# A change to a kernel

A Trainium2 kernel in raw Bass. Each change is traced through the code before it is run; then its result is given, and at the end why.

## The inputs

From the reference program:

~~~python
D_MODEL = 1024
BATCH = 1
SEQ = 256
DEPTH = 2
N_HEADS = 16
HEAD_DIM = D_MODEL // N_HEADS
MOBA_BLOCK = 256
MOBA_TOPK = 3
Q_CHUNK = 32
ROPE_THETA = 10000.0
RWKV_HEAD = 64
RWKV_HEADS = D_MODEL // RWKV_HEAD
DECAY_LORA = 64
AAA_LORA = 64
GATE_LORA = 128
LNX_EPS = 64e-5
D_FF = ((8 * D_MODEL // 3 + 127) // 128) * 128
CONV_WIDTH = 3
N_MIXERS = 2
N_ATTN_LAYERS = (DEPTH + N_MIXERS - 1) // N_MIXERS
N_RWKV_LAYERS = DEPTH // N_MIXERS
RMS_EPS = 1e-6
_first_inputs = first_inputs
_narrow_inputs = first_inputs
CHUNK = 64
Q_BLOCK = 128
MEM_LEN = 256
ROPE_THETA_2 = 500000.0
LN_EPS = 1e-5
DEEPNORM_ALPHA = (2.0 * DEPTH) ** 0.25
DEEPNORM_BETA = (8.0 * DEPTH) ** -0.25
DIFF_HEADS = 8
DIFF_HEAD_DIM = 64
DIFF_ROPE_DIM = DIFF_HEAD_DIM // 4
MLA_HEADS = 8
MLA_Q_RANK = 256
MLA_KV_RANK = 256
MLA_ROPE_DIM = 32
MLA_NOPE_DIM = 96
MLA_V_DIM = 128
IDX_HEADS = 16
IDX_DIM = 64
IDX_ROPE_DIM = IDX_DIM // 4
IDX_TOPK_MAX = 256
MEM_HEADS = 4
N_GROUPS = 4
EXPERTS_PER_GROUP = 4
def setup_inputs(seed=0):
    out = dict(first_inputs(seed))
    for name, value in second_inputs(seed + 1).items():
        if name != "x":
            out[name + "_2"] = value
    return out
def setup_inputs(seed=0):
    import zlib
    import numpy as np
    out = dict(_drawn_inputs(seed))
    spreads = {}
    factors = {'a_lambda_2': 8.0,
     'a_subln_g_2': 8.0,
     'b_q_norm_g_2': 8.0,
     'b_kv_norm_g_2': 8.0,
     'moe_b_group_2': 8.0,
     'moe_b_expert_2': 8.0}
    for name, (base, spread) in spreads.items():
        noise = np.random.default_rng([zlib.crc32(name.encode()), seed]).standard_normal(out[name].shape)
        drawn = base * np.exp(spread * noise) if base else spread * noise
        out[name] = jnp.asarray(drawn.astype(out[name].dtype))
    for name, factor in factors.items():
        out[name] = (out[name] * factor).astype(out[name].dtype)
    return out
~~~

## The kernel

This version passes the check below. Parts that the changes do not touch are left out, as marked.

~~~python
import math
from collections import namedtuple
from contextlib import ExitStack, contextmanager
import numpy as np
import concourse.bass as bass
from concourse import mybir
F32 = mybir.dt.float32
F32R = mybir.dt.float32r
I32 = mybir.dt.int32
ALU = mybir.AluOpType
ACT = mybir.ActivationFunctionType
AX = mybir.AxisListType.X
P = 128
SEQ = 256
D = 1024
T = SEQ // P
KD = D // P
# ... lines 18 to 29 left out
CHUNK = 64
NCH = SEQ // CHUNK
HEADS, HD = 16, 64
# ... lines 33 to 58 left out
    def up(self, step=1, runs=1):
        self.count += step * runs
        return self.sem
    def at(self, n):
        return self.base + n
def build_program(nc, d, out):
    with ExitStack() as ctx:
# ... lines 66 to 74 left out
        cos0, sin0 = sb("cos0", [P, T, HD]), sb("sin0", [P, T, HD])
# ... lines 76 to 80 left out
        bonus = sb("bonus", [P, NCH, KD])
# ... lines 82 to 103 left out
        def blk(i):
            return span(i, i + 1)
        def fill(pe, n, b=7):
            wide = ident[:].rearrange("p (o f) -> p o f", o=1).broadcast_to([P, 2, P])
            for _ in range(n):
                pe.matmul(bank(b)[:, 0:2 * P].rearrange("p (o f) -> p o f", o=2), ident[:], wide, start=True, stop=True, skip_group_check=True)
        def tok(i):
            return blk(i).rearrange("p (t f) -> p t f", t=T)
        def fm(i):
            return blk(i).rearrange("p (k s) -> p k s", k=KD)
# ... lines 114 to 124 left out
        def link(eng, name, ins, step=1):
# ... lines 126 to 189 left out
            link(dve, "dve_step", dve.scalar_tensor_tensor(x, x, scale, product, ALU.mult, ALU.add))
# ... lines 191 to 196 left out
                    link(dve, "dve_step", dve.tensor_tensor(h[:, t, :], h[:, t, :], rows[:, 0, :], ALU.mult))
# ... lines 198 to 200 left out
                        link(dve, "dve_step", dve.tensor_tensor(h[:, t, :], h[:, t, :], rows[:, 1, :], ALU.add))
# ... lines 202 to 224 left out
                link(dve, "dve_step", dve.tensor_tensor(ms, mean, mean, ALU.mult))
# ... lines 226 to 401 left out
        def rope(dve, x, heads, dh, at, rot, cos, sin, tmp):
# ... lines 403 to 406 left out
            def wide(c):
                return c.rearrange("p (o f) -> p o f", o=1).broadcast_to([P, heads, c.shape[-1]])
            dve.tensor_tensor(a, v, wide(cos), ALU.mult)
            dve.tensor_tensor(b[:, :, 0:half], v[:, :, half:rot], wide(sin[:, 0:half]), ALU.mult)
            link(dve, "dve_step", dve.tensor_tensor(b[:, :, half:rot], v[:, :, 0:half], wide(sin[:, half:rot]), ALU.mult))
# ... lines 412 to 504 left out
        def project(units, dest=None, src=None, rotary=None, residual=None, row_src=(), loads_due=None, norm=None):
            src = xT if src is None else src
            j0 = next_unit(units)
            with split_operands(BUFS, COLS) as (xs, ws), new_block() as block:
# ... lines 509 to 540 left out
                def load_rows(sp):
                    for i, r in enumerate(row_src):
                        sp.dma_start(rows[:, i, :], r.rearrange("(o f) -> o f", o=1).broadcast_to([P, D])).then_inc(rows_in.up(16), 16)
# ... lines 544 to 695 left out
                                link(dve, "dve_step", dve.tensor_scalar(rs[:, b, :], rs[:, b, :], nlam[:], None, ALU.mult))
# ... lines 697 to 746 left out
        tables = blk(2)
        inv = tables[:, 0:24]
        lam = tables[:, 64:64 + 4 * HD].rearrange("p (a f) -> p a f", a=4)
# ... lines 750 to 752 left out
        lsum, lexp, lprod = stat[:, 4:6], stat[:, 6:8], tables[:, 1024:1024 + 2 * HD].rearrange("p (a f) -> p a f", a=2)
# ... lines 754 to 763 left out
            def step(ins):
                link(dve, "dve_step", ins)
# ... lines 766 to 815 left out
        def ffn_stage(n_units, layer, norm, row_src=(), ahead=()):
# ... lines 817 to 820 left out
            with ExitStack() as space:
# ... lines 822 to 824 left out
                act_out = blk(0)[:, 0:1024].rearrange("p (b f s) -> p b f s", b=2, f=2)
                conv = blk(0)[:, 1024:2048].rearrange("p (b f s) -> p b f s", b=2, f=2)
# ... lines 827 to 838 left out
                with new_block() as block:
# ... lines 840 to 879 left out
                    def _(act):
# ... lines 881 to 891 left out
                        for n, r in enumerate(row_src):
                            act.dma_start(rows[:, n, :], r.rearrange("(o f) -> o f", o=1).broadcast_to([P, D])).then_inc(rows_in.up(16), 16)
# ... lines 894 to 966 left out
        def first_attention():
            project(6, norm=split_norm("rms", col("norm_mix", 0, KD), z=tok(0), first=True), dest=lambda u, t: tok(u // 2)[:, t, (u % 2) * COLS:(u % 2 + 1) * COLS],
                    rotary=lambda u: (8, HD, 0, HD, cos0, sin0, blk(3)) if u < 4 else None)
# ... lines 970 to 972 left out
            attention(HEADS, lambda m, t: [fm(3)[hs(m), m // 2, t * P:(t + 1) * P]], lambda m: [fm(4)[hs(m), m // 2, :]],
                      lambda m, kt: tok(2)[:, kt, m * HD:(m + 1) * HD], HD, lambda m, t: tok(5)[:, t, m * HD:(m + 1) * HD],
                      HD ** -0.5, True, (blk(6), blk(7)), halves=True)
            project(2, residual=1.0, norm=from_rows(tok(5)))
        def rwkv():
            BKs = span(3, 5).rearrange("p (m c w s) -> p m c w s", m=KD, c=NCH, w=2)
            UV = span(6, 8).rearrange("p (c g m v) -> p c g m v", c=NCH, g=2, m=KD)
# ... lines 980 to 987 left out
            ARs = [tails[i].rearrange("p (m c w s) -> p m c w s", m=KD, c=NCH // 2, w=2) for i in (3, 0)]
# ... lines 989 to 1004 left out
            def half(g):
                return slice(64 * g, 64 * g + 64)
            def by_chunk(x):
                return x.rearrange("p m (c s) -> p m c s", c=NCH)
# ... lines 1009 to 1011 left out
            with new_block() as block:
# ... lines 1013 to 1019 left out
                def _(dve):
                    def step(ins):
                        link(dve, "dve_step", ins)
                    link(dve, "dve_step", dve.tensor_tensor(xx[:, :, 1:SEQ], xT[:, :, 0:SEQ - 1], xT[:, :, 1:SEQ], ALU.subtract))
                    link(dve, "dve_step", dve.tensor_scalar(xx[:, :, 0:1], xT[:, :, 0:1], -1.0, None, ALU.mult))
# ... lines 1025 to 1077 left out
                    dve.tensor_copy(bonus[:].rearrange("p c m -> p (c m)"), bank(4)[:, 0:NCH * KD])
                @block.tensor
                def _(pe):
# ... lines 1081 to 1091 left out
                    def up(n, wo, hid):
                        for f in range(4):
                            pe.wait_ge(evac.sem, evac.at(n + f - 3))
                            for m in range(2):
                                c = (2 * f + m) * P
                                last = pe.matmul(bank((n + f) % 4)[:, m * SEQ:(m + 1) * SEQ], wo[:, c:c + P], hid, start=True, stop=True)
                            last.then_inc(mm.up(), 1)
# ... lines 1099 to 1119 left out
                    pe.wait_ge(g2_in.sem, g2_in.at(16))
                    up(G_OUT, g2, hg)
                    pe.wait_ge(mix_ready[3].sem, mix_ready[3].at(KD))
                    for u in range(2):
                        by_features(1 + u, "k", K_OUT + 2 * u)
                    pe.wait_ge(mix_ready[4].sem, mix_ready[4].at(KD))
                    by_features(3, "r", R_OUT)
                    pe.wait_ge(c_in.sem, c_in.at(64))
                    pe.wait_ge(sq.sem, sq.at(1))
                    for m in range(KD):
                        last = pe.matmul(bank(4)[0:HEADS, 0:SEQ], heads16[:, m, :], xT[:, m, :], start=(m == 0), stop=(m == KD - 1))
                    last.then_inc(ss_mm.up(), 1)
                    by_features(4, "r", R_OUT + 2)
                    pe.wait_ge(inv_ready.sem, inv_ready.at(1))
                    for m in range(KD):
                        last = pe.matmul(bank(4 + m // 2)[:, (m % 2) * SEQ:(m % 2 + 1) * SEQ], spread[:, m, :], rin, start=True, stop=True)
                        if m % 2:
                            last.then_inc(wide_mm.up(), 1)
                    pe.wait_ge(mix_ready[5].sem, mix_ready[5].at(KD))
                    by_tokens(5, "v", V_OUT)
                    pe.wait_ge(rk_ready.sem, rk_ready.at(1))
                    pe.wait_ge(wide_used.sem, wide_used.at(1))
                    for c in range(NCH):
                        for m in range(KD):
                            for g in range(2):
                                last = pe.matmul(bank(4)[half(1 - g), c * KD + m:c * KD + m + 1], xT[half(g), m, c * CHUNK:(c + 1) * CHUNK], pair[half(g), g:g + 1], start=True, stop=True)
                    last.then_inc(bonus_mm.up(), 1)
                    by_tokens(6, "v", V_OUT + 2)
                stream(block, 6)
                @block.scalar
                def _(act):
                    act.dma_start(g2, d["w_lora"][:, 4096:5120]).then_inc(g2_in.up(16), 16)
                    for o, x in ((reset, d["reset"]), (heads16, d["heads16"]), (spread, d["spread"]), (pair, d["pair"])):
                        act.dma_start(o, x).then_inc(c_in.up(16), 16)
                    act.dma_start(gm, d["gmask"]).then_inc(masks_in.up(16), 16)
                    act.dma_start(lmask, d["lmask"]).then_inc(masks_in.up(16), 16)
                    def product(n):
                        act.wait_ge(mm.sem, mm.at(n + 1))
                        return bank(n % 4)
                    for n, hid, rank, fn in ((W_HID, hw, 64, ACT.Tanh), (A_HID, ha, 64, ACT.Copy), (G_HID, hg, 128, ACT.Sigmoid)):
                        act.activation(hid, product(n)[0:rank, 0:SEQ], fn).then_inc(evac.up(), 1)
                    for n, dst, bias in ((W_OUT, sgm, "w0"), (A_OUT, ax, "a0")):
                        for f in range(4):
                            src = product(n + f)
                            for m in range(2):
                                k = 2 * f + m
                                ins = act.activation(dst[:, k, :], src[:, m * SEQ:(m + 1) * SEQ], ACT.Sigmoid, bias=col(bias, k))
                            ins.then_inc(evac.up(), 1)
                    def copy_features(dst, n, f):
                        act.copy(dst[:, 2 * f:2 * f + 2, :], product(n + f).rearrange("p (m s) -> p m s", m=2)).then_inc(evac.up(), 1)
                    def copy_values(u):
                        for t in range(T):
                            src = product(V_OUT + 2 * u + t)
                            for part in range(2):
                                x = src[half(part), :].rearrange("p (m g v) -> p m g v", m=4, g=2)
                                for g in range(2):
                                    ins = act.copy(UV[half(1 - g), 2 * t + part, g, 4 * u:4 * u + 4, :], x[:, :, g, :])
                            ins.then_inc(evac.up(), 1)
                    for f in range(4):
                        copy_features(gT, G_OUT, f)
                    for f in range(4):
                        copy_features(kx, K_OUT, f)
                    act.wait_ge(kk_raw.sem, kk_raw.at(KD))
                    act.activation(xT[:], kk, ACT.Square).then_inc(sq.up(), 1)
                    for f in range(2):
                        copy_features(rx, R_OUT, f)
                    act.wait_ge(ss_mm.sem, ss_mm.at(1))
                    act.activation(root, bank(4)[0:HEADS, 0:SEQ], ACT.Sqrt).then_inc(nrm.up(), 1)
                    act.wait_ge(kx_ready.sem, kx_ready.at(1))
                    act.activation(scratch, cum, ACT.Exp, scale=DECAY).then_inc(exp_ready.up(), 1)
                    act.wait_ge(diff_ready.sem, diff_ready.at(1))
                    act.wait_ge(exp_ready.sem, exp_ready.at(1))
                    act.activation(cum, cum, ACT.Exp, scale=-DECAY).then_inc(exp_ready.up(), 1)
                    act.activation(sgm, sgm, ACT.Exp, scale=DECAY).then_inc(exp_ready.up(), 1)
                    for f in range(2, 4):
                        copy_features(rx, R_OUT, f)
                    copy_values(0)
                    act.wait_ge(exp_used.sem, exp_used.at(4))
                    for g in range(2):
                        act.copy(BKs[half(g), :, :, 1 - g, :], by_chunk(kx)[half(g)])
# ... lines 1200 to 1206 stand in the diff
            XF = spare[:, 1536:2048].rearrange("p (m s) -> p m s", m=KD)
            ST = mask.rearrange("p t s -> p (t s)").rearrange("p (m v) -> p m v", m=KD)
            gms = [gm, rows[:, 0, 512:640]]
            lnx = [rows[:, i, 0:512] for i in range(2)]
            POWERS = 5
            GROUP = KD // 2
            VY, NT_BANK, X_BANK, M_BANK, STEP_BANK = 0, 2, 4, 6, 7
            def BK(m, c):
                return BKs[:, m, c, :, :].rearrange("p w s -> p (w s)")
            def AR(m, c):
                return ARs[c // 2][:, m, c % 2, :, :].rearrange("p w s -> p (w s)")
            def before(c, g):
                return G[c % 2][:, g, :, half(g)]
            def pairs(q):
                return slice(GROUP * q, GROUP * (q + 1))
            def by_pair(x):
                return x.rearrange("p (m s) -> p m s", m=KD)
            def heads_of(q):
                return [(m, m % GROUP, g) for m in range(GROUP * q, GROUP * (q + 1)) for g in range(2)]
            ALL = heads_of(0) + heads_of(1)
            def nt_out(q):
                return bank(NT_BANK + q).rearrange("p (m w s) -> p m w s", m=GROUP, w=2)
            def x_out(q):
                return bank(X_BANK + q)[:, 0:GROUP * 64].rearrange("p (m s) -> p m s", m=GROUP)
            with new_block() as block:
                c_in = sig("small_loaded")
                n = {x: sig(x) for x in ("bk_turned", "bk_copied", "g_ready", "g_masked", "m_ready", "an_begun", "x_begun",
                                         "values_done", "rhs_ready", "rhs_copied0", "rhs_copied1", "u_ready", "u_copied", "y_ready",
                                         "state_ready", "state_updated", "y_copied", "z_ready", "z_turned", "z_gated", "masks_made")}
                powers_ready, powers_copied, x_ready, x_added = ([sig(x + str(q)) for q in range(2)] for x in ("powers_ready", "powers_copied", "x_ready", "x_added"))
                def wait(eng, name, count):
                    eng.wait_ge(n[name].sem, n[name].at(count))
                @block.sync
                def _(sp):
                    for i, x in enumerate((d["lnx_w"], d["lnx_b"])):
                        by_half = x.rearrange("(o m g v) -> o g m v", o=1, m=KD, g=2)
                        for g in range(2):
                            sp.dma_start(by_pair(lnx[i])[half(1 - g)], by_half[:, g].broadcast_to([64, KD, HD])).then_inc(c_in.up(16), 16)
                @block.tensor
                def _(pe):
                    def products(c):
                        for q in range(2):
                            if c:
                                pe.wait_ge(x_added[q].sem, x_added[q].at(POWERS * c))
                        for q in range(2):
                            for m, i, g in heads_of(q):
                                last = pe.matmul(bank(NT_BANK + 2 * g + q)[:, i * P:(i + 1) * P], BK(m, c)[half(g)], AR(m, c)[half(g)], start=True, stop=True)
                            last.then_inc(n["g_ready"].up(), 1)
                            if q == 0:
                                if c >= 3:
                                    wait(pe, "z_gated", c - 2)
                                for m, i, g in ALL:
                                    last = pe.matmul(bank(M_BANK)[half(g), m * 64:(m + 1) * 64], ARs[c // 2][half(g), m, c % 2, g, :], BKs[half(g), m, c, g, :], start=True, stop=True)
                                last.then_inc(n["m_ready"].up(), 1)
                    def operands(c, j, m, g):
                        n = NT[j % 2][half(g), m]
                        return n[:, 0, :], n[:, 1, :] if j else before(c, g)[half(g), m, :]
                    def power(c, j, q):
                        if j == 0:
                            wait(pe, "an_begun", 2 * c + q + 1)
                            wait(pe, "g_masked", 4 * c + 2 * q + 2)
                        else:
                            pe.wait_ge(powers_copied[q].sem, powers_copied[q].at(POWERS * c + j))
                        if j < POWERS:
                            for m in range(GROUP * q, GROUP * (q + 1)):
                                for w in range(2 if j < POWERS - 1 else 1):
                                    for g in range(2):
                                        x = operands(c, j, m, g)
                                        last = pe.matmul(nt_out(q)[half(g), m % GROUP, w, :], x[1 - w], x[w], start=True, stop=True)
                            last.then_inc(powers_ready[q].up(), 1)
                        if j:
                            if j == 1:
                                wait(pe, "x_begun", 2 * c + q + 1)
                            else:
                                pe.wait_ge(x_added[q].sem, x_added[q].at(POWERS * c + j - 1))
                            for m, i, g in heads_of(q):
                                last = pe.matmul(x_out(q)[half(g), i, :], NT[j % 2][half(g), m, 0, :], X[j % 2][half(g), m, :], start=True, stop=True)
                            last.then_inc(x_ready[q].up(), 1)
                    def values(c):
                        if c:
                            wait(pe, "y_copied", 2 * c)
                        for m in range(KD):
                            for g in range(2):
                                last = pe.matmul(bank(VY + g)[:, m * 64:(m + 1) * 64], G[c % 2][half(1 - g), g, m, :], UV[half(1 - g), c, g, m, :],
                                                 start=(m == 0), stop=False, skip_group_check=True)
                        last.then_inc((n["values_done"] if c else n["rhs_ready"]).up(), 1)
                    def z_turn(c):
                        wait(pe, "z_ready", c + 1)
                        for m, i, g in ALL:
                            last = pe.matmul(bank(M_BANK)[half(g), m * CHUNK:(m + 1) * CHUNK], Z[half(1 - g), m * HD:(m + 1) * HD], ident[half(1 - g), half(1 - g)], start=True, stop=True)
# ... lines 1297 to 1304 left out
                    for c in range(NCH):
                        ahead = c + 1 < NCH
# ... lines 1307 to 1310 left out
                        if c:
                            wait(pe, "state_updated", c)
                            wait(pe, "values_done", c)
# ... lines 1314 to 1316 left out
                        if ahead:
                            wait(pe, "bk_copied", 2 * c + 2)
                            products(c + 1)
                        for g in range(2):
                            wait(pe, f"rhs_copied{g}", c + 1)
# ... lines 1322 to 1327 left out
                        wait(pe, "u_copied", 2 * c + 2)
                        for m, i, g in ALL:
                            last = pe.matmul(bank(VY + g)[half(1 - g), m * 64:(m + 1) * 64], G[c % 2][half(g), g, m, half(1 - g)], UV[half(g), c, g, m, :],
                                             start=False, stop=(m == KD - 1), skip_group_check=True)
                        last.then_inc(n["y_ready"].up(), 1)
                        if ahead:
                            for m, i, g in ALL:
                                last = pe.matmul(bank(STEP_BANK)[half(g), m * 64:(m + 1) * 64], BKt[:, m, half(g)], UV[:, c, g, m, :], start=True, stop=True)
# ... lines 1336 to 1339 left out
                        if c:
                            z_turn(c - 1)
                        if ahead:
                            for j in range(2, POWERS):
                                for q in range(2):
                                    power(c + 1, j, q)
                            values(c + 1)
                            for q in range(2):
                                power(c + 1, POWERS, q)
                    wait(pe, "z_gated", NCH - 1)
                    z_turn(NCH - 1)
                @block.scalar
                def _(act):
                    def copy_powers(c, j, q):
                        if c == NCH:
                            return
                        act.wait_ge(powers_ready[q].sem, powers_ready[q].at(POWERS * c + j + 1))
                        w = slice(0, 2) if j < POWERS - 1 else slice(0, 1)
                        act.copy(NT[(j + 1) % 2][:, pairs(q), w, :], nt_out(q)[:, :, w, :]).then_inc(powers_copied[q].up(), 1)
                    act.wait_ge(masks_in.sem, masks_in.count)
                    for f in range(2):
                        ins = act.copy(gms[1][:, half(1 - f)], gm[:, half(f)])
                    ins.then_inc(n["masks_made"].up(), 1)
                    for j in range(POWERS):
                        for q in range(2):
                            copy_powers(0, j, q)
                    for c in range(NCH):
                        for f in range(2 if c + 1 < NCH else 0):
                            wait(act, "bk_turned", 2 * c + f + 1)
                            act.copy(BKt[:, 4 * f:4 * f + 4, :], bank(NT_BANK + f).rearrange("p (m s) -> p m s", m=4)).then_inc(n["bk_copied"].up(), 1)
                        wait(act, "rhs_ready", c + 1)
                        act.copy(R[half(0)], by_pair(bank(VY)[0:64, :])).then_inc(n["rhs_copied0"].up(), 1)
                        wait(act, "u_ready", c + 1)
                        for g in range(2):
                            act.copy(UV[half(g), c, g, :, :], by_pair(bank(STEP_BANK)[half(g), :])).then_inc(n["u_copied"].up(), 1)
                        copy_powers(c + 1, 0, 0)
                        wait(act, "y_ready", c + 1)
                        if c:
                            wait(act, "z_ready", c)
                        for g in range(2):
                            act.copy(by_pair(Y)[half(1 - g)], by_pair(bank(VY + g)[half(1 - g), :])).then_inc(n["y_copied"].up(), 1)
                        copy_powers(c + 1, 0, 1)
                        copy_powers(c + 1, 1, 0)
                        copy_powers(c + 1, 1, 1)
                        act.wait_ge(sig("centred").sem, sig("centred").at(c + 1))
                        act.activation(W1, Y, ACT.Square).then_inc(sig("squares_ready").up(), 1)
                        copy_powers(c + 1, 2, 0)
                        copy_powers(c + 1, 2, 1)
                        copy_powers(c + 1, 3, 0)
                        copy_powers(c + 1, 3, 1)
                        act.wait_ge(sig("mean_square").sem, sig("mean_square").at(c + 1))
                        act.activation(stat[:, 32:40], stat[:, 16:24], ACT.Sqrt).then_inc(sig("row_root").up(), 1)
                        copy_powers(c + 1, 4, 0)
                        copy_powers(c + 1, 4, 1)
                @block.vector
                def _(dve):
                    def step(ins):
                        link(dve, "dve_step", ins)
                    def by_head(s):
                        return s.rearrange("p (a o) -> p a o", o=1).broadcast_to([P, KD, HD])
                    sm = stat[:, 0:8]
                    wide_g = [x.rearrange("p (o s) -> p o s", o=1).broadcast_to([P, 4, P]) for x in gms]
                    wide_l = lmask.rearrange("p (o s) -> p o s", o=1).broadcast_to([P, GROUP, CHUNK])
                    wide_i = [ident[:, half(g)].rearrange("p (o s) -> p o s", o=1).broadcast_to([P, GROUP, CHUNK]) for g in range(2)]
                    def begin(c):
                        for q in range(2):
                            wait(dve, "g_ready", 2 * c + q + 1)
                            for g in range(2):
                                dve.tensor_tensor(G[c % 2][:, g, pairs(q), :], bank(NT_BANK + 2 * g + q).rearrange("p (m s) -> p m s", m=GROUP), wide_g[g], ALU.mult).then_inc(n["g_masked"].up(), 1)
                            if q == 0:
                                wait(dve, "m_ready", c + 1)
                            dve.tensor_tensor(NT[0][:, pairs(q), 0, :], by_pair(bank(M_BANK))[:, pairs(q), :], wide_l, ALU.mult).then_inc(n["an_begun"].up(), 1)
                        for q in range(2):
                            wait(dve, "g_masked", 4 * c + 2 * q + 2)
                            for g in range(2):
                                ins = dve.tensor_tensor(X[1][half(g), pairs(q), :], before(c, g)[half(g), pairs(q), :], wide_i[g][half(g)], ALU.add)
                            ins.then_inc(n["x_begun"].up(), 1)
                    def add_x(c, j, q):
                        if c == NCH:
                            return
# ... lines 1420 to 1425 stand in the diff
                    dve.wait_ge(masks_in.sem, masks_in.count)
                    wait(dve, "masks_made", 1)
                    begin(0)
                    for j in range(1, POWERS + 1):
                        for q in range(2):
                            add_x(0, j, q)
                    dve.wait_ge(c_in.sem, c_in.at(64))
                    for c in range(NCH):
                        wait(dve, "rhs_ready", c + 1)
                        dve.tensor_copy(R[half(1)], by_pair(bank(VY + 1)[half(1), :])).then_inc(n["rhs_copied1"].up(), 1)
                        if c + 1 < NCH:
                            begin(c + 1)
                            wait(dve, "state_ready", c + 1)
                            new = by_pair(bank(STEP_BANK))
                            decay = pc[:, :, c:c + 1].broadcast_to([P, KD, HD])
# ... lines 1441 to 1446 stand in the diff
                        step(dve.tensor_scalar(sm, sm, 1.0 / HD, None, ALU.mult))
                        add_x(c + 1, 1, 1)
                        dve.tensor_tensor(by_pair(Y), by_pair(Y), by_head(sm), ALU.subtract).then_inc(sig("centred").up(), 1)
                        if c:
                            gate(c - 1)
                        add_x(c + 1, 2, 0)
                        add_x(c + 1, 2, 1)
                        dve.wait_ge(sig("squares_ready").sem, sig("squares_ready").at(c + 1))
                        step(dve.tensor_reduce(sm, by_pair(W1), AX, ALU.add))
# ... lines 1456 to 1476 stand in the diff
        def ln_cols(i):
            return col("ln_g", i * KD, KD), col("ln_b", i * KD, KD)
        def memory_kv():
            project_features(None, memK, act_aside=tables_act, dve_aside=tables_dve, norm=from_rows(tok(1)))
            project(2, dest=lambda u, t: memV[:, t, u * COLS:(u + 1) * COLS], norm=from_rows(tok(1)))
        def differential():
            project(6, dest=lambda u, t: tok(2 + u // 2)[:, t, (u % 2) * COLS:(u % 2 + 1) * COLS],
                    rotary=lambda u: (8, HD, 0, DIFF_ROPE, cosd, sind, blk(5)) if u < 4 else None)
            transpose_all([(tok(2), fm(6)), (tok(3), fm(7))])
            def hs(m):
                return slice(64 * (m % 2), 64 * (m % 2) + 64)
            o = tok(5)
            attention(16, lambda m, t: [fm(6)[hs(m), m // 2, t * P:(t + 1) * P]], lambda m: [fm(7)[hs(m), m // 2, :]],
                      lambda m, kt: tok(4)[:, kt, (m // 2) * P:(m // 2 + 1) * P], P, lambda m, t: o[:, t, (m // 2) * P:(m // 2 + 1) * P],
                      HD ** -0.5, True, (blk(8), blk(9)), diff=True, halves=True)
            with new_block() as block:
                sq, ms, root = sig("squares_ready"), sig("mean_square"), sig("row_root")
                o3 = blk(5).rearrange("p (a f) -> p a f", f=P)
                @block.tensor
                def _(pe):
                    fill(pe, 14)
                @block.scalar
                def _(act):
                    act.activation(blk(2), blk(5), ACT.Square).then_inc(sq.up(), 1)
                    act.wait_ge(ms.sem, ms.at(1))
                    act.activation(stat[:, 16:32], stat[:, 0:16], ACT.Sqrt).then_inc(root.up(), 1)
                @block.vector
                def _(dve):
                    dve.wait_ge(sq.sem, sq.at(1))
                    link(dve, "dve_step", dve.tensor_reduce(stat[:, 0:16], blk(2).rearrange("p (a f) -> p a f", f=P), AX, ALU.add))
                    dve.tensor_scalar(stat[:, 0:16], stat[:, 0:16], 1.0 / P, LN_EPS, ALU.mult, ALU.add).then_inc(ms.up(), 1)
                    link(dve, "dve_step", dve.tensor_scalar(stat[:, 48:49], col("subln", 0), 1.0 - LAMBDA_INIT, None, ALU.mult))
                    dve.wait_ge(root.sem, root.at(1))
                    link(dve, "dve_step", dve.reciprocal(stat[:, 32:48], stat[:, 16:32]))
                    link(dve, "dve_step", dve.tensor_tensor(o3, o3, stat[:, 32:48].rearrange("p (a o) -> p a o", o=1).broadcast_to([P, 16, P]), ALU.mult))
            project(2, residual=ALPHA, row_src=(d["ln_g"][0], d["ln_b"][0]), norm=from_rows(o, stat[:, 48:49]))
        def cross_attention(layer):
            project_features(xT, fm(2), norm=split_norm("ln", *ln_cols(3 * layer)))
            o = tok(3)
            attention(4, lambda m, t: [fm(2)[:, 2 * m + i, t * P:(t + 1) * P] for i in range(2)], lambda m: [memK[:, 2 * m + i, :] for i in range(2)],
                      lambda m, kt: memV[:, kt, m * 256:(m + 1) * 256], 256, lambda m, t: o[:, t, m * 256:(m + 1) * 256],
                      256 ** -0.5, False, (blk(4), blk(5)))
            project(2, residual=ALPHA, row_src=(d["ln_g"][3 * layer + 1], d["ln_b"][3 * layer + 1]), norm=from_rows(o))
        def mixture(layer, gain, shift, store=None):
            row_src = (d["ln_g"][3 * layer + 2], d["ln_b"][3 * layer + 2])
            scale_bias, unscaled[:] = list(unscaled) + [True], []
            own_norm = Norm("ln", gain, shift, h, False)
            close_part()
            close_part()
            space = ExitStack()
            opened[0] += 1
            w = space.enter_context(nc.sbuf_tensor(f"routing{layer}", [P, BLK], F32))[:]
            put, *parts_h = [space.enter_context(nc.sbuf_tensor(f"{x}{layer}", [P, BLK], F32R))[:] for x in ("places", "token_h", "token_l")]
            parts_h = [x.rearrange("p (t f) -> p t f", t=T) for x in parts_h]
            split_rows = space.enter_context(nc.sbuf_tensor(f"expert_rows{layer}", [P, BLK], F32R))[:]
            wide = space.enter_context(nc.sbuf_tensor(f"expert_inputs{layer}", [P, 2 * BLK], F32))[:]
            lg, key = w[:, 0:40].rearrange("p (t n) -> p t n", t=T), w[:, 40:48].rearrange("p (t n) -> p t n", t=T)
            gsel, es = w[:, 48:56].rearrange("p (t n) -> p t n", t=T), w[:, 56:64].rearrange("p (t n) -> p t n", t=T)
            eg = w[:, 64:96].rearrange("p (t e g) -> p t e g", t=T, e=4)
            oh1, oh2 = w[:, 96:104].rearrange("p (t n) -> p t n", t=T), w[:, 104:112].rearrange("p (t n) -> p t n", t=T)
            es2, gexp = w[:, 112:120].rearrange("p (t n) -> p t n", t=T), w[:, 120:128].rearrange("p (t n) -> p t n", t=T)
            gmx, kmx, m1, m2 = w[:, 128:130], w[:, 130:132], w[:, 132:134], w[:, 134:136]
            gsum, dm, de, den = w[:, 136:138], w[:, 138:140], w[:, 140:142], w[:, 142:144]
            w1, w2, tmp = w[:, 144:146], w[:, 146:148], w[:, 148:156].rearrange("p (t n) -> p t n", t=T)
            comb = stat[:, 64:96].rearrange("p (t g e) -> p t g e", t=T, g=4)
            bias, rank = w[:, 192:212], w[:, 212:216]
            sel, place = w[:, 224:256].rearrange("p (t g e) -> p t g e", t=T, g=4), w[:, 256:288]
            tri, ones, slot_no = w[:, 512:512 + P], w[:, 640:640 + P], w[:, 768:768 + SLOTS_E]
            hids = w[:, 1024:1152].rearrange("p (f s) -> p f s", f=2)
            put_w = blk(2)
            xs = [wide[:, b * BLK:(b + 1) * BLK].rearrange("p (k s) -> p k s", k=KD) for b in range(2)]
            y_high, y_low, sw = split_rows[:, 0:512], split_rows[:, 512:1024], split_rows[:, 1024:2048].rearrange("p (e s) -> p e s", e=4)
            sg, hid_tok, slot_weight = w[:, 1152:1408], w[:, 1408:1664], w[:, 1664:1680]
            QUAD = 4 * SLOTS_E
            UQ = EU // N_GROUPS
            QUARTERS = [(t, c) for t in range(T) for c in range(2)]
            rowsE = wide.rearrange("p (e s) -> p e s", e=N_EXPERTS)
            hid = blk(2)[:, 0:1024].rearrange("p (b f s) -> p b f s", b=2, f=2)
            act_out = blk(2)[:, 1024:2048].rearrange("p (b f s) -> p b f s", b=2, f=2)
            j0 = next_unit(EU)
# ... lines 1557 to 1566 left out
            with new_block() as block:
# ... lines 1568 to 1604 left out
                def load_rows(act):
                    act.wait_ge(scaled.sem, scaled.at(1))
                    for n, r in enumerate(row_src):
                        act.dma_start(rows[:, n, :], r.rearrange("(o f) -> o f", o=1).broadcast_to([P, D])).then_inc(rows_in.up(16), 16)
# ... lines 1609 to 1613 left out
                def _(pe):
# ... lines 1615 to 1634 left out
                    def dense():
# ... lines 1636 to 1642 left out
                        for e in range(N_EXPERTS):
                            if e >= 8 and e % 2 == 0:
                                pe.wait_ge(weights_in.sem, weights_in.at(e // 2 - 3))
                            for t in range(T):
                                c = comb[:, t, e // 4, e % 4:e % 4 + 1].broadcast_to([P, P])
# ... lines 1648 to 1828 left out
                def _(dve):
                    def step(ins):
                        link(dve, "dve_step", ins)
                    def w4(x):
                        return x.rearrange("p (t o) -> p t o", o=1).broadcast_to([P, T, 4])
                    wr = rank.rearrange("p (o n) -> p o n", o=1).broadcast_to([P, T, 4])
# ... lines 1835 to 1847 left out
                    step(dve.tensor_tensor(lg, bank(4)[:, 0:T * ROUTE].rearrange("p (t n) -> p t n", t=T), bias.rearrange("p (o n) -> p o n", o=1).broadcast_to([P, T, ROUTE]), ALU.add))
                    first_max(lg[:, :, 0:4], gmx, gsel)
                    dve.tensor_tensor(gexp, lg[:, :, 0:4], w4(gmx), ALU.subtract).then_inc(e_in.up(), 1)
                    for t in range(T):
                        el = lg[:, t, 4:ROUTE].rearrange("p (g e) -> p e g", g=4)
                        ins = dve.tensor_tensor(eg[:, t], el, gsel[:, t:t + 1, :].broadcast_to([P, 4, 4]), ALU.mult)
# ... lines 1854 to 1860 left out
                    for t in range(T):
                        g = gsel[:, t, :].rearrange("p (g o) -> p g o", o=1).broadcast_to([P, 4, 4])
                        ins = dve.tensor_tensor(sel[:, t], tmp[:, t:t + 1, :].broadcast_to([P, 4, 4]), g, ALU.mult)
# ... lines 1864 to 1872 left out
                    def by_expert(x, es):
                        return x.rearrange("p (t e o) -> p t e o", t=T, o=1)[:, :, es, :].broadcast_to([P, T, es.stop - es.start, SLOTS_E])
                    EARLY, LATE = slice(0, 4), slice(4, N_EXPERTS)
                    def put_places(es_, done):
                        number = slot_no.rearrange("p (a b s) -> p a b s", a=1, b=1).broadcast_to([P, T, es_.stop - es_.start, SLOTS_E])
# ... lines 1878 to 1888 left out
                    for t in range(T):
                        g = gsel[:, t, :].rearrange("p (g o) -> p g o", o=1).broadcast_to([P, 4, 4])
                        ins = dve.tensor_tensor(comb[:, t], tmp[:, t:t + 1, :].broadcast_to([P, 4, 4]), g, ALU.mult)
                    step(ins)
                    def dense():
                        scale(dve)
                        dve.wait_ge(weights_in.sem, weights_in.at(PAIRS))
                        def body(i, u, r):
# ... lines 1897 to 1902 left out
                            dve.tensor_tensor(act_out[:, b], act_out[:, b], e.broadcast_to([P, 2, SEQ]), ALU.mult).then_inc(weighted.up(1, r), 1)
# ... lines 1904 to 1946 left out
                def _(sp):
                    sp.dma_start(bias, d["route_b"][layer].rearrange("(o f) -> o f", o=1).broadcast_to([P, ROUTE])).then_inc(got.up(16), 16)
                    sp.dma_start(w[:, 512:512 + 2 * P + SLOTS_E], d["slots"]).then_inc(got.up(16), 16)
                    sp.dma_start(rank, d["rank"].rearrange("(o f) -> o f", o=1).broadcast_to([P, 4])).then_inc(got.up(16), 16)
# ... lines 1951 to 1966 left out
        def sparse_mla():
            cin = blk(2)[:, 0:T * 640].rearrange("p (t f) -> p t f", t=T)
            kpad = blk(3)[:, 1024:2048].rearrange("p (t a f) -> p t a f", t=T, a=4)
            cT = blk(4)[:, 0:1024].rearrange("p (k s) -> p k s", k=4)
            kiT = blk(4)[:, 1024:1280]
# ... lines 1972 to 1974 left out
            with new_block() as block:
# ... lines 1976 to 2000 left out
                def _(act):
# ... lines 2002 to 2006 left out
                    for t in range(T):
                        for a in range(2):
                            act.activation(blk(5)[:, (2 * t + a) * 256:(2 * t + a + 1) * 256], cin[:, t, a * 256:(a + 1) * 256], ACT.Square, accum_out=ss[:, t, a:a + 1]).then_inc(sq.up(), 1)
# ... lines 2010 to 2016 left out
                def _(dve):
                    def step(ins):
                        link(dve, "dve_step", ins)
# ... lines 2020 to 2029 left out
                    tmp = blk(5)[:, 1024:1536]
# ... lines 2031 to 2041 left out
                    for t in range(T):
                        dve.wait_ge(tp.sem, tp.at(t + 1))
                        for a, g in enumerate(("q_norm", "kv_norm")):
                            g3 = col(g, 0, 2).rearrange("p (k o) -> p k o", o=1).broadcast_to([P, 2, P])
# ... lines 2046 to 2048 left out
            with new_block() as block:
# ... lines 2050 to 2104 left out
                def _(dve):
                    scale_rows(dve)
                    tmp = blk(4)[:, 1280:2048]
# ... lines 2108 to 2114 left out
            score, left = blk(5)[:, 0:512], blk(5)[:, 512:1024]
            relus = blk(6).rearrange("p (b s) -> p b s", b=4)
# ... lines 2117 to 2165 left out
            attention(KD, lambda m, t: [qT[:, m, t * P:(t + 1) * P]], lambda m: [kT[:, m, :]], lambda m, kt: v_tok[:, kt, m * P:(m + 1) * P], P,
                      lambda m, t: tok(5)[:, t, m * P:(m + 1) * P], (MLA_ROPE + MLA_NOPE) ** -0.5, True, (blk(2), blk(3)))
# ... lines 2168 to 2171 left out
        ffn_stage(FU, 1, split_norm("rms", col("norm_ffn", KD, KD), z=tok(0)), row_src=(d["norm_final"],), ahead=[
            (tok(1), d["mem"].rearrange("(t p) f -> p t f", p=P)), (mask[:], d["chunk_mask"]), (cols[:, 0:LN_COLS], d["ln_cols"]), (posn[:], d["pos"]),
            (inv, d["inv"].rearrange("(o f) -> o f", o=1).broadcast_to([P, 24])),
            (lam.rearrange("p a f -> p (a f)"), d["lam"].rearrange("(o f) -> o f", o=1).broadcast_to([P, 4 * HD]))])
# ... lines 2176 to 2194 left out
def _constants():
    f = np.float32
    pos = np.arange(SEQ, dtype=f)
    e0 = np.arange(0, HD, 2, dtype=f) / f(HD)
# ... lines 2199 to 2207 left out
    head = np.arange(D) // HD
    onehot = (head[:, None] == np.arange(HEADS)[None, :]).astype(f)
    s_, t_ = np.arange(CHUNK)[:, None], np.arange(CHUNK)[None, :]
    before, upto = (s_ < t_).astype(f), (s_ <= t_).astype(f)
# ... lines 2212 to 2259 left out
~~~

## The check

Each version is built for the chip and then run in the instruction-level simulator with its race detector on. The run must end, and the outputs must be finite and agree with the reference within bounds. A version can fail by a data race, a semaphore race, a deadlock, NaN or inf, wrong values, a read of memory that it has not written, or a refusal by the build. The simulator fills memory that was never written with NaN and refuses most reads of bytes that still belong to an earlier tile.

## Change 1, to the kernel above

~~~diff
--- before.py
+++ after.py
@@ -1200,7 +1200,7 @@
                     copy_values(1)
             G = [blk(i).rearrange("p (g m s) -> p g m s", g=2, m=KD) for i in range(2)]
             BKt = blk(2)[:, 0:1024].rearrange("p (m s) -> p m s", m=KD)
-            Y, Z, W1 = blk(2)[:, 1024:1536], blk(8)[:, 0:512], blk(8)[:, 512:1024]
+            Y, Z, W1, W2 = blk(2)[:, 1024:1536], blk(8)[:, 0:512], blk(8)[:, 512:1024], blk(8)[:, 1024:1536]
             NT = [blk(5)[:, i * 1024:(i + 1) * 1024].rearrange("p (m w s) -> p m w s", m=KD, w=2) for i in range(2)]
             X = [spare[:, i * 512:i * 512 + 512].rearrange("p (m s) -> p m s", m=KD) for i in range(2)]
             R = spare[:, 1024:1536].rearrange("p (m v) -> p m v", m=KD)
@@ -1420,6 +1420,13 @@
                         dve.wait_ge(x_ready[q].sem, x_ready[q].at(POWERS * c + j))
                         o = (XF if j == POWERS else X[(j + 1) % 2])[:, pairs(q), :]
                         dve.tensor_tensor(o, X[j % 2][:, pairs(q), :], x_out(q), ALU.add).then_inc(x_added[q].up(), 1)
+                    def add_bonus(c):
+                        for g in range(2):
+                            r = half(1 - g)
+                            w = bonus[r, c, :].rearrange("p (m o) -> p m o", o=1).broadcast_to([64, KD, HD])
+                            ins = dve.tensor_tensor(by_pair(W2)[r], UV[r, c, g, :, :], w, ALU.mult)
+                        step(ins)
+                        step(dve.tensor_tensor(W2, W2, lnx[1], ALU.add))
                     def gate(c):
                         wait(dve, "z_turned", c + 1)
                         dve.tensor_tensor(xT[:, :, c * CHUNK:(c + 1) * CHUNK], by_pair(bank(M_BANK)), gT[:, :, c * CHUNK:(c + 1) * CHUNK], ALU.mult).then_inc(n["z_gated"].up(), 1)
@@ -1441,6 +1448,8 @@
                             if c:
                                 step(dve.tensor_tensor(ST, ST, new, ALU.add))
                             dve.tensor_tensor(ST, ST if c else new, decay, ALU.mult).then_inc(n["state_updated"].up(), 1)
+                        if c + 1 == NCH:
+                            add_bonus(c)
                         wait(dve, "y_copied", 2 * c + 2)
                         step(dve.tensor_reduce(sm, by_pair(Y), AX, ALU.add))
                         add_x(c + 1, 1, 0)
@@ -1456,21 +1465,17 @@
                         add_x(c + 1, 3, 0)
                         dve.tensor_scalar(stat[:, 16:24], sm, 1.0 / HD, LNX_EPS, ALU.mult, ALU.add).then_inc(sig("mean_square").up(), 1)
                         add_x(c + 1, 3, 1)
-                        for g in range(2):
-                            r = half(1 - g)
-                            w = bonus[r, c, :].rearrange("p (m o) -> p m o", o=1).broadcast_to([64, KD, HD])
-                            ins = dve.tensor_tensor(by_pair(W1)[r], UV[r, c, g, :, :], w, ALU.mult)
-                        step(ins)
+                        if c + 1 < NCH:
+                            add_bonus(c)
                         add_x(c + 1, 4, 0)
                         add_x(c + 1, 4, 1)
-                        step(dve.tensor_tensor(W1, W1, lnx[1], ALU.add))
                         add_x(c + 1, 5, 0)
                         add_x(c + 1, 5, 1)
                         dve.wait_ge(sig("row_root").sem, sig("row_root").at(c + 1))
                         step(dve.reciprocal(stat[:, 48:56], stat[:, 32:40]))
                         step(dve.tensor_tensor(by_pair(Y), by_pair(Y), by_head(stat[:, 48:56]), ALU.mult))
                         step(dve.tensor_tensor(Y, Y, lnx[0], ALU.mult))
-                        dve.tensor_tensor(Z, Y, W1, ALU.add).then_inc(n["z_ready"].up(), 1)
+                        dve.tensor_tensor(Z, Y, W2, ALU.add).then_inc(n["z_ready"].up(), 1)
                     gate(NCH - 1)
             project(2, residual=1.0, loads_due=3)
         memK, memV = fm(0), tok(1)
~~~

### Trace

1. Hunks in order.
 - Hunk 1 adds the name `W2 = blk(8)[:, 1024:1536]`, 512 fp32 columns, beside `Z` (0:512) and `W1` (512:1024).
 - Hunk 2 adds `add_bonus(c)`: two multiplies of `UV[r, c, g]` by `bonus[r, c]` into `W2`, then `W2 + lnx[1]`, both ended with `step`.
 - Hunk 3 calls `add_bonus(c)` before `wait(dve, "y_copied", 2 * c + 2)` when c = 3.
 - Hunk 4 replaces the old bonus multiply by `add_bonus(c)` for c = 0, 1, 2, drops the later `W1 + lnx[1]`, and lets `Z` read `W2`.
 - No PSUM bank, no new semaphore; the only counter altered is `dve_step`.

2. Shapes and engine rules. `by_pair(W2)[r]` is [64, 8, 64], from 512 columns over KD = 8. `UV[r, c, g, :, :]` is [64, 8, 64] from the view "p (c g m v)". `bonus[r, c, :]` is [64, 8], broadcast to [64, KD, HD]. All three match. `lnx[1]` is `rows[:, 1, 0:512]`, [128, 512], equal to `W2`. For g = 0, r is partitions 64 to 127; for g = 1, 0 to 63. Both SBUF inputs of each multiply start at the same partition, 64 or 0, so the quadrant hang that the Trainium skill's VectorE page describes for differing starts does not arise. Outputs are SBUF fp32. Legal.

3. Who writes what `add_bonus` reads? `bonus` is written by `dve.tensor_copy(bonus[:]...)` in the earlier block, on the same engine. `UV[half(1 - g), ...]` is written by `copy_values(0)` and `copy_values(1)` on the scalar engine in that earlier block; those targets are exactly `UV[half(1 - g), 2 * t + part, g, ...]`, so c = 3 is t = 1, part = 1, and both u fill m 0:4 and 4:8. `lnx[1]` comes from the sync DMAs: 2 tensors times 2 halves, 16 each, 64 in all; `dve.wait_ge(c_in.sem, c_in.at(64))` stands before the loop over c. So the moved read at c = 3 keeps its cover. The block change orders the earlier writers as it does for the tensor engine's read of UV in `values`.

4. Does the early call at c = 3 now overlap a writer? Formerly the multiply ran after `y_copied` 8, hence after `u_copied`. Now it can run while the scalar engine executes `act.copy(UV[half(g), c, g, :, :], ...)`. For g = 0 that writes partitions 0:64 of the g = 0 columns; the vector engine reads partitions 64:128 of them. For g = 1 the halves swap. Each 512-column g range is separate, so even on partitions 64:128 the read is of g = 0 columns and the write of g = 1 columns. The bytes are disjoint. The tensor engine only reads UV. No conflict.

5. `W2` reuse across trips. c = 0: `add_bonus(0)` writes all 512 columns on both halves, then adds `lnx[1]`, then `Z` reads. c = 1: `add_bonus(1)` overwrites after `Z` of c = 0. The read and the overwrite are on the vector engine, whose queue the Trainium skill calls strict FIFO. Is the read finished? `Z` increments `z_ready`, and before the scalar engine writes the next `Y` it does `wait(act, "z_ready", c)`; that copy leads to `y_copied` 4, which the vector engine waits for before `add_bonus(1)`. So for c = 1 and 2 there is a semaphore chain as well.

6. At c = 3 that chain is missing, because `add_bonus(3)` is before `y_copied` 8. The intervening vector instructions are `wait(dve, "rhs_ready", 4)` and the copy to `R[half(1)]`; the state part is skipped, as c + 1 = 4. Does something still order `Z` of c = 2 before the write? Both instructions are on one in-order engine, and the later one writes what the earlier one read. The VectorE page states that the next operation ordinarily waits for the pipe to drain, and warns that this does not make read-after-write safe; this is write-after-read. Elements are streamed in order, and the later write comes after the R copy and its own pipe latency. Further, `rhs_ready` 4 is incremented by the tensor engine only after work for trip 3 and does not itself cover Z. The kernel has the same shape of dependency elsewhere on one engine: `sm` and `stat` reuse. Write-after-read in program order holds from the FIFO.

7. Read-after-write inside `add_bonus`. The g = 0 multiply has no increment; `step(ins)` marks the g = 1 multiply. The add then reads both halves. The body of `link` is left out; its use before dependent instructions shows it as increment plus wait. Vector completion being in order, the g = 1 completion covers g = 0; `begin` leans on the same with `ins.then_inc(n["x_begun"].up(), 1)` after two halves. The removed code had this pair too, but with `add_x` calls between. At c = 3 `add_x` returns at once (`if c == NCH: return`), so the old c = 3 trip already ran multiply, step, add adjacently. The final `step` on the add precedes `Z`, with further steps at `reciprocal` and `Y` between.

8. `W1` after the change. The scalar engine writes it with `act.activation(W1, Y, ACT.Square)` after `centred` c + 1; the vector engine reads it in `step(dve.tensor_reduce(sm, by_pair(W1), AX, ALU.add))`. The next Square waits for the next `centred`, which the vector engine raises after that linked reduce. Nothing else reads `W1`. `Z` must now take `W2`, and it does. The value is Y·lnx[0] + (UV·bonus + lnx[1]), the same sum.

9. Deadlock. `add_bonus` waits on nothing but `dve_step`. At c = 3 it delays only the wait for `y_copied` 8, which depends on the tensor and scalar engines; they need `rhs_copied1` 4, raised before the call. At c = 2 the order of `add_x(3, 4, q)` after the bonus is as before. `z_gated` 3, awaited by the tensor engine before `z_turn(3)`, comes from `gate(2)`, after `centred` in trip 3; no cycle.

10. Does another live tensor hold `blk(8)[:, 1024:1536]`? Printed tenants of this phase: G in 0 and 1, BKt and Y in 2, BKs in 3 and 4, NT in 5, UV in 6 and 7, Z and W1 in 8, X, R, XF in `spare`, ST in `mask`, `lnx` and `gms[1]` in `rows`. The placements of `pc`, `gT`, `gm`, `lmask` and `tails` (lines 980 to 1004, partly) are left out. `gT` spans 2048 columns and is read throughout, so it cannot be in block 8, whose first half is overwritten by Z and W1. `gm` is used last in `begin(3)` and `lmask` likewise, while `pc` is read up to c = 2, all after the first W2 write; if any were there, values would go wrong. The printed lines show no such placement. No read of `W2` precedes its full write.

11. Weighing. No fault is met in the printed lines. The riskiest new accesses are the c = 3 read of UV beside the scalar copy, closed by the opposite halves `UV[half(g), ...]` and `half(1 - g)`, and the overwrite of `W2` after `Z`, closed by the vector queue order. The residual doubt is an unseen tenant of block 8's third quarter, which would give wrong values. The forecast is that the version will pass.

Verdict before the run: it passes the check (chance of passing: 82 in 100).

### Result

The version failed with a data race.

~~~text
RaceCondition: Single-core race (core 0)
WRITE(arena2_8) without proper synchronization with prior op READ(arena2_8) which is DVE instruction #643, but this WRITE is only synchronized with DVE instructions through #642.
Prior Instruction I-6373 : DVE TensorTensor wait:S[dve_step]>=88 out=[dt.float32@arena2_8_set+4096:[[8192, 128], [1, 512]]] in=[dt.float32@arena0_0_set+5120:[[6144, 128], [1, 512]], dt.float32@arena2_8_set+5120:[[8192, 128], [1, 512]]] op=AluOpType.add  update:S[z_ready]++1
Current Instruction I-6376 : DVE TensorTensor out=[dt.float32@arena2_8_set+529408:[[8192, 64], [1, 512]]] in=[dt.float32@arena2_8_set+527360:[[8192, 64], [1, 512]], dt.float32@bonus_set+2072:[[32, 64], [1, 8], [0, 64]]] op=AluOpType.mult 
~~~

## Trying a fix

The message sets WRITE I-6376 against READ I-6373, DVE instruction #643. I-6373 is `Z` of c = 2: it reads `W2` at +5120 and raises `z_ready`. I-6376 is the first multiply of `add_bonus(3)`: UV offset 527360 is 64 * 8192 + 3072, chunk 3, and its output 529408 is 64 * 8192 + 5120, the `W2` just read. The DVE is known finished only through #642. For c = 1 and 2 the `y_copied` wait carries `z_ready`; the added call under `if c + 1 == NCH:` precedes that wait, and the single `W2` is reused. Step 6 took queue order for enough. This repair waits for completion of that `Z`: `z_ready` at c, placed only before the early call, keeps the call early.

~~~diff
--- before.py
+++ after.py
@@ -1450,4 +1450,5 @@
                             dve.tensor_tensor(ST, ST if c else new, decay, ALU.mult).then_inc(n["state_updated"].up(), 1)
                         if c + 1 == NCH:
+                            wait(dve, "z_ready", c)
                             add_bonus(c)
                         wait(dve, "y_copied", 2 * c + 2)
~~~

At c = 3 the wait asks for three `z_ready` increments, which `Z` of trips 0 to 2 has issued, so both multiplies follow the last read of `W2`. No deadlock arises: the awaited instruction is earlier on the same engine. The fourth increment comes after this wait, so no count is disturbed. The UV halves stay disjoint from the scalar copies. What remains is an unseen tenant of the third quarter of block 8; passing is likely. Chance of passing: 91 in 100.

The patched version passed the check.

The pass confirms that the `z_ready` edge closes the one missing order and that nothing else fails this check; the patched version was not run on a chip. The patch puts that order into the program with a real semaphore wait. On trn2, by the model named below, the multiply waits for `Z` even without it, so there the patch does no more than satisfy the check. A wait was not the only possible repair: given free columns, a second buffer used on alternate trips would also have removed the pair. Moving the call below the `y_copied` wait would also order the pair, but would undo the early call.

## Why change 1 failed

The rule is the race detector's: issue order on the vector engine is not completion. Before the change every bonus multiply stood behind that trip's `y_copied` wait, hence behind the previous `Z`.

On trn2, by the VectorE page's model of held instructions, the multiply's inputs start in quadrant 2 and those of `Z` in quadrant 0, so it waits for `Z`: only the checker objects.

The trace in hindsight. Step 6 failed. It found the exact pair and the missing chain, then closed it with "Write-after-read in program order holds from the FIFO." The FIFO gives issue order; that the checker accepts it as completion order was assumed. The code argued otherwise: `step` links dependent operations on one engine, and the other engines that use `Z` or rewrite `Y` wait for `z_ready`. On the vector engine no printed line before the patch does.

Step 6's support, "`sm` and `stat` reuse", is false as an example of bare FIFO order: those reuses lie behind `dve_step`, `squares_ready`, `row_root` and the `z_ready` to `y_copied` chain.

Step 11 repeated the error with "closed by the vector queue order". Step 5's chain for c = 1 and 2 is right, as is step 4's disjoint `UV` halves. The unseen tenant of block 8 that steps 10 and 11 feared did not show: the patched version gave values within bounds.

To carry over. When a vector-engine write is moved ahead of a cross-engine wait, check whether that wait was the only semaphore path back from an earlier vector read of the same buffer; this checker does not accept queue order for write-after-read.
